# A change to a kernel

A Trainium2 kernel in raw Bass. Each change is traced through the code before it is run; then its result is given, and at the end why.

## The inputs

From the reference program:

~~~python
D_MODEL = 1024
BATCH = 1
SEQ = 1024
DEPTH = 2
GRID_W = 64
CTX_LEN = 256
HEAD_DIM = 64
ROPE_THETA = 10000.0
EPS = 1e-6
Q_BLOCK = 128
NEG_INF = -1e30
ATTN_SCALE = HEAD_DIM ** -0.5
A_HEADS = 8
A_KV_HEADS = 2
B_HEADS = 8
B_KV_HEADS = 2
B_WINDOW = 128
C_WIDTH = 512
C_CONV = 31
D_HEADS = 8
NA_KH = 8
NA_KW = 16
A_Q = A_HEADS * HEAD_DIM
A_KV = A_KV_HEADS * HEAD_DIM
B_Q = B_HEADS * HEAD_DIM
B_KV = B_KV_HEADS * HEAD_DIM
D_W = D_HEADS * HEAD_DIM
EVEN_WIDTHS = (A_Q, A_KV, A_KV, A_Q, B_Q, B_KV, B_KV, B_Q)
ODD_WIDTHS = (C_WIDTH, C_WIDTH, C_WIDTH, D_W, D_W, D_W, D_W)
EVEN_IN = sum(EVEN_WIDTHS)
ODD_IN = sum(ODD_WIDTHS)
EVEN_MIX = A_Q + B_Q
ODD_MIX = C_WIDTH + D_W
DEPTH_2 = 1
CHUNK = 64
N_MIXERS = 4
GLA_HEADS = 4
GLA_DK = (D_MODEL // 2) // GLA_HEADS
GLA_DV = D_MODEL // GLA_HEADS
GLA_GATE_RANK = 16
GLA_TAU = 16.0
GLA_IN = 2 * GLA_HEADS * GLA_DK + 2 * GLA_HEADS * GLA_DV + GLA_GATE_RANK
POOL_WINDOWS = (2, 4, 8, 16)
POOL_GROUPS = len(POOL_WINDOWS)
def setup_inputs(seed=0):
    out = dict(first_inputs(seed))
    for name, value in second_inputs(seed + 1).items():
        if name != "x":
            out[name + "_2"] = value
    return out
def setup_inputs(seed=0):
    import zlib
    import numpy as np
    out = dict(_drawn_inputs(seed))
    spreads = {}
    factors = {'mod_b': 3.976,
     'norm_g': 5.072,
     'a_q_gain': 8.0,
     'a_k_gain': 8.0,
     'b_sink': 8.0,
     'c_dw_b': 8.0,
     'c_ln_g': 7.54,
     'c_ln_b': 8.0,
     'd_rpb': 8.0,
     'ffn_norm_w_2': 4.266,
     'final_norm_w_2': 2.838,
     'gla_norm_w_2': 4.95,
     'ffn_conv_b_2': 4.321}
    for name, (base, spread) in spreads.items():
        noise = np.random.default_rng([zlib.crc32(name.encode()), seed]).standard_normal(out[name].shape)
        drawn = base * np.exp(spread * noise) if base else spread * noise
        out[name] = __import__('jax').numpy.asarray(drawn.astype(out[name].dtype))
    for name, factor in factors.items():
        out[name] = (out[name] * factor).astype(out[name].dtype)
    return out
~~~

## The kernel

This version passes the check below. Parts that the changes do not touch are left out, as marked.

~~~python
from contextlib import ExitStack
import concourse.bass as bass
from concourse import mybir
from concourse.alu_op_type import AluOpType as ALU
ACT = mybir.ActivationFunctionType
F32 = mybir.dt.float32
AX_X = mybir.AxisListType.X
P = 128
LAT, CTX, D = 1024, 256, 1024
TOK = LAT + CTX
KT = D // P
BANK = 512
# ... lines 13 to 87 left out
def group_plan(sizes):
    items = [(g, j) for g, n in enumerate(sizes) for j in range(n)]
    first = [sum(sizes[:g]) for g in range(len(sizes) + 1)]
    steps = [dict() for _ in range(len(items) + 24)]
    at = -1
    for n, (g, j) in enumerate(items):
        steps[n]["F"] = n
        at = max(at + 1, first[g + 1] + 3)
# ... lines 96 to 111 left out
    return items, first, steps
def program(nc, wall, wdown, wglr, wgate2, vec, xl_in, xc_in, consts, ropes, bmask, dmask, rpb, out):
    with ExitStack() as ctx:
# ... lines 115 to 340 left out
        c2_read = sem("up_blocks21_22_read")
        x_added = sem("residual_first_block22_part_added")
        c12_read = sem("up_block12_read")
        def slot(t):
            return (t % 2) * SLOT
        def tile(ph, kind, i=0):
            t = TINDEX[(ph, kind, i)]
            return t, slot(t)
        NORM_CTX = ("n0", "n1")
        X_BASE = {"n1": 0, "n2": 8, "n4": 16, "n5": 24}
        G_BASE = {"dk_ctx": 0, "cg_end": 10, "od_end": 24, "gla_end": 40}
        H_READY_OUT = 32
        RS_STEP = {"n1": 1, "n2": 2, "n4": 3, "n5": 4}
        SQU_BASE, b = {}, 0
        for name, n in [("n0", 7), ("n1", 6), ("ln", 3), ("n2", 6), ("n4", 6), ("n5", 6)]:
            SQU_BASE[name] = b
            b += n
        SQ_BASE, HN_BASE, H_BASE = {}, {}, {}
        sq_order = [("n0", 8), ("evA", 5), ("n1", 8), ("ln", 4), ("n2", 8), ("n4", 8), ("n5", 8)]
        b = 0
        for name, n in sq_order:
            SQ_BASE[name] = b
            b += n
        ms_order = [("n0", 1), ("evA", 5), ("n1", 1), ("ln", 1), ("n2", 1), ("n4", 1), ("n5", 1)]
        MS_BASE, b = {}, 0
        for name, n in ms_order:
            MS_BASE[name] = b
            b += n
        scale_q = DH ** -0.5
        MASK_PREV, MASK_NEXT = area(SCR + 6656, P), area(SCR + 6656 + P, P)
        DEN_ROWS = area(SCR + 6912, 2 * P)
        LOW = [XL[:, k, :] for k in range(KT)] + [area(SCR + 1024 * i, 1024) for i in range(6)]
        HIGH = [area(22016 + 4 * TOK + 1024 * i, 1024) for i in range(5)]
        XC_LOW, XC_HIGH = XC[:, 0:1024], XC[:, 1024:2048]
        def group_a(qt, ctx_q):
            c0 = (LAT if ctx_q else 0) + qt * P
            return {"q": (c0, c0 + P), "keys": [(i, None) for i in ((QT, QT + 1) if ctx_q else range(QT + 2))]}
        def group_b(qt, ctx_q):
            if ctx_q:
                return group_a(qt, True)
            near = [(qt - 1, MASK_PREV)] * (qt > 0) + [(qt, None)] + [(qt + 1, MASK_NEXT)] * (qt < QT - 1)
            return {"q": (qt * P, (qt + 1) * P), "keys": near + [(QT, None), (QT + 1, None)]}
        S_T, NM_BC, PV_O, MISC = 0, 4 * BANK, 6 * BANK, 7 * BANK
        ctx_lat = [(q, True) for q in range(2)] + [(q, False) for q in range(QT)]
        soft = {}
        for name, groups, ring, g_rows in (("A", [group_a(*x) for x in ctx_lat], LOW + HIGH, 0),
                                           ("B", [group_b(*x) for x in ctx_lat], LOW, 4)):
            items, first, plan = group_plan([len(gr["keys"]) for gr in groups])
            at = {"groups": groups, "items": items, "first": first, "plan": plan, "ring": ring[:-2], "sums": [XC_HIGH, ring[-1]],
                  "maxes": [XC_LOW, ring[-2]], "g_rows": g_rows,
                  "sink": name == "B"}
            for x in ("st", "filled", "maxed", "max_t", "reduced", "neg_max", "bcast", "shifted", "exped", "pooled",
                      "pv", "o_out", "den", "recip", "r_bcast", "mixed") + (("masked", "sink_out",) if name == "B" else ()):
                at[x] = sem(f"att{name}_{x}")
            at["g0"] = 0 if name == "A" else 10
            at["is_masked"] = [groups[g]["keys"][j][1] is not None for g, j in items]
            at["max_before"] = [first[g] - g for g in range(len(groups) + 1)]
            at["misc"] = []
            for st in plan:
                for half in range(2):
                    at["misc"] += [("MT", st[f"M{half}"], half)] if f"M{half}" in st else []
                at["misc"] += [("MIX", st["MIX"], 0)] if "MIX" in st else []
                at["misc"] += [("DEN", st["DEN"], 0)] if "DEN" in st else []
            soft[name] = at
        den_rows = sem("attention_denominators_in_sbuf")
# ... lines 406 to 414 stand in the diff
        def misc_free(at, use):
            i = at["misc"].index(use)
            if i == 0:
                return None
            kind, g, h = at["misc"][i - 1]
            return (at["reduced"], 2 * g + h + 1) if kind == "MT" else (at["recip" if kind == "DEN" else "mixed"], g + 1)
        PAIRS = QT * HEADS // 2
        WIDTH = D_LOCAL + CTX
        DP = [area(4096, 2, WIDTH), area(5888, 2, WIDTH), area(12800, 2, WIDTH)]
        DPT = area(14592, 2, 2 * WIDTH)
        BT = [XFLAT[:, 0:HEADS * D_LOCAL], area(7680, HEADS * D_LOCAL)]
        BT_MASK = [XFLAT[:, HEADS * D_LOCAL + s * D_LOCAL:HEADS * D_LOCAL + (s + 1) * D_LOCAL] for s in range(2)]
        RES_S = [area(26624 + i * BANK, BANK).rearrange("p (k m) -> p k m", k=4) for i in range(4)]
        EVO_S = [area(12288 + i * BANK, BANK).rearrange("p (k m) -> p k m", k=4) for i in range(4)]
        RES_T = [area(4096 + i * 2048, 2048).rearrange("p (k n) -> p k n", k=4) for i in range(4)]
        RES_IN = {"evO": (G[:, 0:4, 0:512], G[:, 0:4, 512:LAT], G[:, 4:8, 0:512], G[:, 4:8, 512:LAT]),
                  "odO": (CG[:, :, 0:512], CG[:, :, 512:LAT], DG[:, :, 0:512], DG[:, :, 512:LAT]),
                  "glaO": (GR[:, 0:4, 0:512], GR[:, 0:4, 512:LAT], GR[:, 4:8, 0:512], GR[:, 4:8, 512:LAT])}
        KQ_S = [RES_S, [XC[:, i * BANK:(i + 1) * BANK].rearrange("p (k m) -> p k m", k=4) for i in range(4)]]
        KQ_T = [area(28672 + i * 2048, 2048).rearrange("p (k n) -> p k n", k=4) for i in range(4)]
        KQ_IN = (HG[:, 0:4, 0:512], HG[:, 0:4, 512:LAT], HG[:, 4:8, 0:512], HG[:, 4:8, 512:LAT])
        KQ_WALL = (0, 2, 12, 14)
        GLR_PS = 6 * BANK
        OD_S = [area(34936 + i * BANK, BANK).rearrange("p (k m) -> p k m", k=4) for i in range(4)]
        def d_local(qt):
            return D_ROWS[qt] * GRID
        def d_tiles(qt):
            return (d_local(qt) + CTX) // P
        D_TB = [4 * BANK, 5 * BANK]
        d_scores = sem("grid_scores_ready")
        d_maxed = sem("grid_scores_masked_and_maxed")
        d_exped = sem("grid_probabilities_ready")
        d_t_ready = sem("grid_transposes_ready")
        d_t_free = [sem(f"grid_transposes{i}_copied") for i in range(2)]
        d_pv = sem("grid_values_ready")
        d_o_out = sem("grid_values_gated")
        d_recip = sem("grid_reciprocals_ready")
        d_r_bcast = sem("grid_reciprocals_broadcast")
        d_mixed = sem("grid_outputs_ready")
        x_saved = sem("residual_saved")
        x_store = nc.dram_tensor("residual_store", (P, KT, LAT), F32, kind="Internal").ap()
        def d_keys(qt, tile_no):
            near = d_local(qt) // P
            return D_BASE[qt] // 2 + tile_no if tile_no < near else QT + tile_no - near
        def d_chunk_tiles(qt, c):
            n = 4 if D_ROWS[qt] == 10 else 3
            return list(range(n * c, min(n * c + n, 2 * d_tiles(qt))))
        TB, OB = 6 * BANK, 7 * BANK
        MROW = area(14336, MOD0 * P)
        SC32 = area(20736, KT, 32)
        ROW_SUM = area(20736 + KT * 32, 2)
        def mod_rows(m, n=1):
            q, r = divmod(m, 4)
            b = (TB if q == 3 else tile("mod0", "mod")[1] + q * BANK) + r * P
            return ps[:, b:b + n * P]
        def ring_of(g):
            if g < MOD0:
                return g if g < WSLOTS else None
            r, i = g - (MOD0 - WSLOTS), g - GBASE["evO"]
            return r if i < 0 else r - 24 if i >= 32 else r - i + i // 4
        def in_ring_at(r):
            g = r + (MOD0 - WSLOTS)
            i = g - GBASE["evO"]
            return r if r < WSLOTS else g if i < 0 else g + 24 if i >= 8 else GBASE["evO"] + 4 * i
        def mod_weights(m):
# ... lines 480 to 498 left out
        def weights_done(g):
# ... lines 500 to 515 left out
            elif ph == "od" and 8 <= i < 12:
                return d_ctx, (i - 8) // 2 + 1
            elif ph == "od" and 2 <= i < 24:
                return u_u2, PAIR0["od"] + i // 2
            elif ph == "od":
                key = (ph, "cgl" if i == 0 else "cv", 0) if i < 2 else (ph, "v", TOK // P - 1)
            elif ph == "gla" and (i < 4 or 12 <= i < 16):
                return u_u2, PAIR0["gla"] + (i // 2 if i < 4 else i // 2 - 4) + 1
            elif ph == "gla" and i >= 16:
                return u_c12, PAIR0["glaR"] + (i - 16) // 2 + 1
            elif ph == "gla" and 4 <= i < 12 and i % 4 < 3:
                return v_used, (i - 4) // 4 * 3 + i % 4 + 1
            elif ph == "gla":
                key = (ph, "v", QT - 1) if i < 8 else (ph, "v", 2 * QT - 1)
            elif ph == "up":
                return (up_ready, i + 1) if i < 2 else (w_sums, 4 * (PAIR0["up"] + i // 2))
            elif ph in ("odO", "glaO") and i >= 2:
# ... lines 533 to 538 left out
        def _(sp):
# ... lines 540 to 547 left out
            for g in range(NW):
# ... lines 549 to 590 left out
                elif not 0 <= g - GBASE["evO"] < 32:
# ... lines 592 to 654 left out
        def _(pool):
# ... lines 656 to 678 left out
            def prob_sums(at):
                for n, (g, j) in enumerate(at["items"]):
# ... lines 681 to 860 left out
        def _(pe):
# ... lines 862 to 1104 left out
                    for x, i in enumerate(d_chunk_tiles(qt, c)):
                        a, i = divmod(i, d_tiles(qt))
                        o = D_TB[tg % 2] + x * P
                        mm = pe.transpose(ps[:, o:o + P], DP[u % 3][:, a, i * P:(i + 1) * P], IDENT)
                    mm.then_inc(d_t_ready, 1)
                def values(u):
                    qt, j = divmod(u, HEADS // 2)
                    for b in range(2):
                        pe.wait_ge(d_t_free[b], 2 * u + 2)
                    if j == 0 and qt:
                        pe.wait_ge(d_o_out, qt)
                    o = PV_O + j * P
                    tiles = d_tiles(qt)
                    for i in range(tiles):
                        kt = d_keys(qt, i)
                        for a in range(2):
                            h = 2 * j + a
                            mm = pe.matmul(ps[64 * a:64 * a + 64, o:o + P], DV[:, kt, h * DH:(h + 1) * DH],
                                           DPT[:, u % 2, (tiles * a + i) * P:(tiles * a + i + 1) * P],
                                           start=(j == 0 and i == 0), stop=(i == tiles - 1), skip_group_check=True)
                    mm.then_inc(d_pv, 1)
                def spread(g):
                    pe.wait_ge(d_recip, g + 1)
                    if g:
                        pe.wait_ge(d_mixed, g)
                    for x in range(4):
                        for half in range(2):
                            h = 2 * x + half
                            mm = pe.matmul(ps[64 * half:64 * half + 64, MISC + x * P:MISC + (x + 1) * P],
                                           ST[:, g % 4, 2, h:h + 1].to_broadcast([P, 64]), IDENT, start=True, stop=True)
                    mm.then_inc(d_r_bcast, 1)
                for s in range(PAIRS + 4):
                    t = s - 2
                    if 0 <= t < PAIRS:
                        transposes(t, 0)
                        transposes(t, 1)
                    if s < PAIRS:
                        scores(s)
                    if 0 <= t < PAIRS:
                        transposes(t, 2)
                        transposes(t, 3)
                    if 0 <= t - 1 < PAIRS:
                        values(t - 1)
                    if s >= 6 and s % 4 == 2:
                        spread(s // 4 - 1)
            def soft_attention(ph, at, tail_part, tail_parts):
                ring, groups, items, first = at["ring"], at["groups"], at["items"], at["first"]
                q1 = PAIR0[ph] + 1
                pe.wait_ge(c2_read, 2 * q1)
                pe.wait_ge(u_copied, 3 * q1)
                def misc_wait(*use):
                    w = misc_free(at, use)
                    if w:
                        pe.wait_ge(*w)
                def max_transposes(g, half):
                    if g == 0 and half == 0:
                        pe.wait_ge(gates_ready, 2 * q1 + 1)
                    pe.wait_ge(at["maxed"], at["max_before"][g + 1])
                    misc_wait("MT", g, half)
                    for x in range(4):
                        mm = pe.transpose(ps[:, MISC + x * P:MISC + (x + 1) * P],
                                          at["maxes"][g % 2][:, (4 * half + x) * P:(4 * half + x + 1) * P], IDENT)
                    mm.then_inc(at["max_t"], 1)
                def fill(n):
                    g, j = items[n]
# ... lines 1170 to 1176 stand in the diff
                    for half in range(2):
                        r = slice(64 * half, 64 * half + 64)
                        o = S_T + (2 * (n % 2) + half) * BANK
                        mm = pe.matmul(ps[:, o:o + BANK], QK[r, 4, kt * P:(kt + 1) * P], QK[r, 0:4, c0:c1],
                                       start=True, stop=True)
                    mm.then_inc(at["st"], 1)
                pe.wait_ge(qk_done, 5 if ph == "evA" else 10)
                pe.wait_ge(v_ready, 10 if ph == "evA" else 20)
                fill(0)
                for i, (st, ahead, behind) in enumerate(zip(at["plan"], at["plan"][1:] + [{}], [{}] + at["plan"])):
                    if "DEN" in behind:
                        g = behind["DEN"]
                        pe.wait_ge(den_rows, at["g0"] + g + 1)
                        for a in range(2):
                            mm = pe.transpose(ps[:, MISC + (2 + a) * P:MISC + (3 + a) * P], DEN_ROWS[:, a * P:(a + 1) * P], IDENT)
                        mm.then_inc(den_t, 1)
                    if "NB" in st:
                        g = st["NB"]
                        pe.wait_ge(at["neg_max"], g + 1)
                        if g == 0:
                            pe.wait_ge(c12_read, q1 + 1)
                            pe.wait_ge(u_copied, 3 * q1 + 3)
                        if g:
                            pe.wait_ge(at["shifted"], first[g])
                        for h in range(HEADS):
                            mm = pe.transpose(ps[:, NM_BC + h * P:NM_BC + (h + 1) * P],
                                              ST[:, g % 4, 1, h:h + 1].to_broadcast([P, P]), IDENT)
                        mm.then_inc(at["bcast"], 1)
                    if "F" in ahead:
                        fill(ahead["F"])
                    for half in range(2):
                        if f"M{half}" in st:
                            max_transposes(st[f"M{half}"], half)
                    if "PV" in st:
                        n = st["PV"]
                        g, j = items[n]
                        kt = groups[g]["keys"][j][0]
                        pe.wait_ge(at["exped"], n + 1)
                        if j == 0 and g:
                            pe.wait_ge(at["o_out"], g)
                        p = ring[n % len(ring)]
                        for kv in range(2):
                            for half in range(2):
                                r = slice(64 * half, 64 * half + 64)
                                o = PV_O + 256 * kv
                                heads = p[:, kv * BANK:(kv + 1) * BANK].rearrange("p (x a q) -> p x a q", x=2, a=2)[:, :, half, :]
                                mm = pe.matmul(ps[r, o:o + 256], VE[:, kt, 64 * kv:64 * kv + 64], heads,
                                               start=(j == 0 and kv == 0), stop=(j == len(groups[g]["keys"]) - 1),
                                               skip_group_check=True)
                        mm.then_inc(at["pv"], 1)
                    if "MIX" in st:
                        g = st["MIX"]
                        pe.wait_ge(at["recip"], g + 1)
                        misc_wait("MIX", g, 0)
                        for x in range(4):
                            for half in range(2):
                                h = 2 * x + half
                                mm = pe.matmul(ps[64 * half:64 * half + 64, MISC + x * P:MISC + (x + 1) * P],
                                               ST[:, g % 4, 2, h:h + 1].to_broadcast([P, 64]), IDENT, start=True, stop=True)
                        mm.then_inc(at["r_bcast"], 1)
                    if "DEN" in st:
                        g = st["DEN"]
                        pe.wait_ge(at["pooled"], at["max_before"][g + 1])
                        misc_wait("DEN", g, 0)
                        for x in range(4):
                            mm = pe.matmul(ps[32 * x:32 * x + 32, MISC:MISC + 2 * P], ONES[:, 0:32],
                                           at["sums"][g % 2][:, 2 * x * P:2 * (x + 1) * P], start=True, stop=True)
                        mm.then_inc(at["den"], 1)
                    i -= len(items)
# ... lines 1246 to 1252 stand in the diff
            def q_part(x):
                mm = product_part(("evB", "qk", 0), even_weight("evB", "q0"), hrow, x, PARTS[x])
                if x == len(PARTS) - 1:
                    mm.then_inc(ps_ready, 1)
            def grow(k, c, n):
                return G[:, k, c:c + n]
            def output_part(x):
                if x == 0:
                    pe.wait_ge(soft["A"]["mixed"], 10)
                    pe.wait_ge(soft["B"]["mixed"], 6)
                product_part(("evO", "res", 1), GBASE["evO"] + 4, grow, x, EARLY_PARTS[x])
            even_half("evA", True)
            soft_attention("evA", soft["A"], q_part, len(PARTS))
            pe.wait_ge(soft["A"]["mixed"], 10)
            even_half("evB", False)
            soft_attention("evB", soft["B"], output_part, len(EARLY_PARTS))
            pe.wait_ge(soft["B"]["mixed"], 10)
            def even_output_pairs():
                g11, _, g21, g22 = RES_IN["evO"]
                t1, t2, t3, t4 = RES_T
                s1, s2, s3, s4 = EVO_S
                q0 = PAIR0["evO"]
                def last_product(q):
                    pe.wait_ge(c2_read, 2 * q + 1)
                    block_product(evo_banks(q)[2], s4, g22, False).then_inc(u_c12, 1)
                for q in range(q0, q0 + RES_PAIRS):
                    j = q - q0
                    w2, w1 = output_weight("evO", 2 * j + 2), output_weight("evO", 2 * j + 3)
                    a1, a2 = W[:, ring_of(w1) % WSLOTS], W[:, ring_of(w2) % WSLOTS]
                    b0, b1, b2 = evo_banks(q)
                    wait_weight(w2)
                    wait_weight(w1)
                    if j:
                        pe.wait_ge(c11_read, q)
                    for x, w in enumerate((a2, a1)):
                        for k in range(KT):
                            mm = pe.matmul(EV_CTX[:, x * CTX:(x + 1) * CTX], w[:, k, :], G[:, k, LAT:TOK],
                                           start=(x == 0 and k == 0), stop=(k == KT - 1), skip_group_check=True)
                    mm.then_inc(gate_ctx, 1)
                    if j < 2:
                        wait_slot(TINDEX[("evO", "res", 0)] + j + 2)
                    else:
                        pe.wait_ge(c2_read, 2 * (q - 2) + 2)
                        pe.wait_ge(u_copied, 3 * (q - 2) + 3)
                    block_product(b1, a1[:, 4:8, :], g21, True)
                    block_product(b0, a1[:, 0:4, :], g11, True).then_inc(u_c11, 1)
                    late_modulation(8 + 3 * (1 + 2 * j), 3)
                    if j:
                        last_product(q - 1)
                    else:
                        pe.wait_ge(h_sums, SUMS0["evO"] + 4)
                    pe.wait_ge(w_sums, 4 * q + 1)
                    if j >= 2:
                        pe.wait_ge(c12_read, q - 1)
                    block_product(b2, s1, t1, True)
                    pe.wait_ge(u_copied, 3 * q + 1)
                    pe.wait_ge(w_sums, 4 * q + 4)
                    block_product(b0, s2, t2, False).then_inc(u_u2, 1)
                    late_modulation(8 + 3 * (2 + 2 * j), 3)
                    pe.wait_ge(c11_read, q + 1)
                    block_product(b1, a2[:, 4:8, :], t4, True)
                    pe.wait_ge(u_copied, 3 * q + 2)
                    block_product(b0, s3, t3, False).then_inc(u_u3, 1)
                last_product(q0 + RES_PAIRS - 1)
# ... lines 1317 to 1535 left out
            def r_part(n):
# ... lines 1537 to 1545 left out
                elif product == 1:
# ... lines 1547 to 1553 left out
                elif product == 2:
# ... lines 1555 to 1560 left out
                elif product == 3:
# ... lines 1562 to 1567 left out
                elif product == 4:
# ... lines 1569 to 1571 left out
                elif product == 5:
# ... lines 1573 to 1660 left out
            for j in range(UP_PAIRS):
# ... lines 1662 to 1669 left out
                elif j == 1:
# ... lines 1671 to 1748 left out
        def _(act):
# ... lines 1750 to 1799 left out
            def even_half(ph, first):
# ... lines 1801 to 1810 left out
                            root("evA", m - 1, RS)
                    else:
                        act.activation(QK[:, m, :], ps[:, o:o + TOK], ACT.Copy,
                                       scale=scale_q if m < 4 else 1.0).then_inc(ps_free[t % 2], 1)
                        act.wait_ge(ps_free[t % 2], t // 2 + 1)
                        act.nop().then_inc(raw_ready, 1)
                for i in range(TOK // P):
                    t, o = ready(ph, "v", i)
                    if i == 0 and not first:
                        act.wait_ge(soft["A"]["pv"], len(soft["A"]["items"]))
                    act.activation(VE[:, i, :], ps[:, o:o + P], ACT.Copy).then_inc(ps_free[t % 2], 1)
                    act.wait_ge(ps_free[t % 2], t // 2 + 1)
                    act.nop().then_inc(v_ready, 1)
                if first:
                    root("evA", 4, RS)
                for j in range(2):
                    q = PAIR0[ph] + j
                    first_gate, second_gate = ev_gates(ph, j)
                    b0, b1, b2 = ev_banks(j)
                    m = (0 if first else 4) + 2 * j
                    act.wait_ge(u_c11, q + 1)
                    act.activation(first_gate[:, 0:512], b0, ACT.Copy).then_inc(u_copied, 1)
                    if j:
                        act.wait_ge(c12_read, q)
                        act.activation(ev_gates(ph, 0)[0][:, 0:LAT], ev_gates(ph, 0)[0][:, 0:LAT], ACT.Silu).then_inc(gates_ready, 1)
                    act.wait_ge(gate_ctx, q + 1)
                    act.activation(second_gate[:, LAT:TOK], EV_CTX[:, 0:CTX], ACT.Silu)
                    act.activation(first_gate[:, LAT:TOK], EV_CTX[:, CTX:2 * CTX], ACT.Silu)
                    act.wait_ge(u_u2, q + 1)
                    act.activation(first_gate[:, 512:LAT], b0, ACT.Copy).then_inc(u_copied, 1)
                    act.activation(second_gate[:, 512:LAT], b2, ACT.Copy).then_inc(p5_copied, 1)
                    act.wait_ge(u_u3, q + 1)
                    act.activation(second_gate[:, 0:512], b1, ACT.Copy).then_inc(u_copied, 1)
                    act.wait_ge(c2_read, 2 * q + 2)
                    act.activation(second_gate[:, 0:LAT], second_gate[:, 0:LAT], ACT.Silu).then_inc(gates_ready, 1)
                act.wait_ge(c12_read, PAIR0[ph] + 2)
                act.activation(ev_gates(ph, 1)[0][:, 0:LAT], ev_gates(ph, 1)[0][:, 0:LAT], ACT.Silu).then_inc(gates_ready, 1)
            def grid_attention():
                act.wait_ge(x_saved, 16 * (KT // 2))
                def exp(u, a):
                    g, h = u // 4, 2 * (u % 4) + a
                    act.wait_ge(d_maxed, 2 * u + a + 1)
                    p = DP[u % 3][:, a, 0:d_local(g) + CTX]
                    act.activation(p, p, ACT.Exp, bias=ST[:, g % 4, 1, h:h + 1], accum_out=ST[:, g % 4, 2, h:h + 1])\
                       .then_inc(d_exped, 1)
                def copy(u, c):
                    tg = 4 * u + c
                    tiles = d_chunk_tiles(u // (HEADS // 2), c)
                    first, n = tiles[0] * P, len(tiles) * P
                    act.wait_ge(d_t_ready, tg + 1)
                    if c == 1 and u >= 2:
                        act.wait_ge(d_pv, u - 1)
                    act.activation(DPT[:, u % 2, first:first + n], ps[:, D_TB[tg % 2]:D_TB[tg % 2] + n], ACT.Copy)\
                       .then_inc(d_t_free[tg % 2], 1)
                for s in range(PAIRS + 4):
                    if 0 <= s - 1 < PAIRS:
                        exp(s - 1, 0)
                    if 0 <= s - 2 < PAIRS:
                        copy(s - 2, 1)
                    if 0 <= s - 1 < PAIRS:
                        exp(s - 1, 1)
                    if 0 <= s - 2 < PAIRS:
                        copy(s - 2, 2)
            def soft_attention(at):
                ring, items = at["ring"], at["items"]
# ... lines 1876 to 1886 stand in the diff
                                act.wait_ge(at["pv"], n - len(ring) + 1)
                                act.wait_ge(at["pooled"], pooled_upto(at, n - len(ring)))
                            o = S_T + 2 * (n % 2) * BANK
                            act.activation(ring[n % len(ring)], ps[:, o:o + 2 * BANK], ACT.Copy).then_inc(at["filled"], 1)
                    if "DEN" in st:
                        g = st["DEN"]
                        act.wait_ge(at["den"], g + 1)
                        act.activation(DEN_ROWS, ps[:, MISC:MISC + 2 * P], ACT.Copy).then_inc(den_rows, 1)
                    if at["sink"] and "NB" in st:
                        g = st["NB"]
                        act.wait_ge(at["neg_max"], g + 1)
                        act.activation(ST[:, g % 4, 3, :], ST[:, g % 4, 3, :], ACT.Exp).then_inc(at["sink_out"], 1)
                    if "B" in (st if at["sink"] else behind):
                        n = (st if at["sink"] else behind)["B"]
                        act.wait_ge(at["shifted"], n + 1)
                        p = ring[n % len(ring)]
                        act.activation(p, p, ACT.Exp).then_inc(at["exped"], 1)
            even_half("evA", True)
            soft_attention(soft["A"])
            even_half("evB", False)
            soft_attention(soft["B"])
            squares("n1")
            root("n1", 0, RT[:, 0:TOK // P])
            act.wait_ge(mod_ready, 2)
            modulate(1, 8)
            t, o = ready("od", "cgl")
            act.activation(SG, ps[:, o:o + LAT], ACT.Sigmoid).then_inc(sig_ready, 1)
            act.wait_ge(sig_ready, 1)
            act.nop().then_inc(ps_free[t % 2], 1)
            def finish(kind, x):
                if kind == "conv":
                    act.activation(x, x, ACT.Sigmoid).then_inc(sig_ready, 1)
                elif kind == "dq":
                    act.activation(x, x, ACT.Copy, scale=scale_q).then_inc(g_ready, 1)
                else:
                    act.activation(x, x, ACT.Silu).then_inc(g_ready, 1)
            for q in range(PAIR0["od"], PAIR0["od"] + OD_PAIRS):
                j = q - PAIR0["od"]
                kind, first, second = od_pair(q)
                b = [x * BANK for x in pair_banks(q)]
                act.wait_ge(u_c11, q + 1)
                if kind == "dg":
                    act.wait_ge(u_done, 4)
                act.activation(first[:, 0:512], ps[:, b[0]:b[0] + BANK], ACT.Copy).then_inc(u_copied, 1)
                if j and od_pair(q - 1)[0] in ("dq", "cg", "dg"):
                    act.wait_ge(c12_read, q)
                    finish(*od_pair(q - 1)[0:2])
                act.wait_ge(u_u2, q + 1)
                act.activation(first[:, 512:LAT], ps[:, b[0]:b[0] + BANK], ACT.Copy).then_inc(u_copied, 1)
                act.wait_ge(u_u3, q + 1)
                if kind == "conv":
                    act.wait_ge(u_done, j + 1)
                act.activation(second[:, 0:512], ps[:, b[0]:b[0] + BANK], ACT.Copy).then_inc(u_copied, 1)
                if kind == "dk":
                    act.wait_ge(d_ctx, (j - 3) + 1)
                    i = 2 * (j - 3)
                    act.activation(DK[:, i:i + 2, LAT:TOK], ps[:, b[1]:b[1] + BANK].rearrange("p (a n) -> p a n", a=2), ACT.Copy)\
                       .then_inc(g_ready, 1)
                else:
                    act.wait_ge(c2_read, 2 * q + 2)
                    finish(kind, second)
            def evac(key, dst, n, func=ACT.Copy, scale=1.0):
                t, o = ready(*key)
                act.activation(dst, ps[:, o:o + n], func, scale=scale).then_inc(ps_free[t % 2], 1)
# ... lines 1951 to 2103 left out
        def _(dve):
# ... lines 2105 to 2327 left out
                    tg = 4 * u + c
                    tiles = d_chunk_tiles(u // (HEADS // 2), c)
                    first, n = tiles[0] * P, len(tiles) * P
                    dve.wait_ge(d_t_ready, tg + 1)
                    if c == 0 and u >= 2:
                        dve.wait_ge(d_pv, u - 1)
                    dve.tensor_copy(DPT[:, u % 2, first:first + n], ps[:, D_TB[tg % 2]:D_TB[tg % 2] + n])\
                       .then_inc(d_t_free[tg % 2], 1)
                def bias_and_maximum(u, a):
                    g, h = u // 4, 2 * (u % 4) + a
                    o = S_T + 2 * a * BANK
                    cls, near = D_CLASS[g], d_local(g)
                    p = DP[u % 3][:, a, :]
                    mx, nm = ST[:, g % 4, 0, h:h + 1], ST[:, g % 4, 1, h:h + 1]
                    if a == 0:
                        dve.wait_ge(d_scores, u + 1)
                        if u >= 3:
                            dve.wait_ge(d_t_ready, 4 * (u - 3) + 4)
                    dve.wait_ge(bias_ready, cls * HEADS + h + 1)
                    link(dve.tensor_tensor_reduce(p[:, 0:near], ps[:, o:o + near],
                                                  BT[cls % 2][:, h * D_LOCAL:h * D_LOCAL + near], 1.0, -3e38,
                                                  ALU.add, ALU.max, mx))
                    link(dve.tensor_tensor_reduce(p[:, near:near + CTX], ps[:, o + near:o + near + CTX], ZERO, 1.0, mx,
                                                  ALU.add, ALU.max, nm))
                    dve.tensor_scalar(nm, nm, -1.0, None, ALU.mult).then_inc(d_maxed, 1)
                def gated(g):
                    return DG[:, :, g * P:(g + 1) * P]
                for s in range(PAIRS + 5):
                    if s >= 7 and s % 4 == 3:
                        g = s // 4 - 1
                        dve.wait_ge(d_pv, 4 * g + 4)
                        dve.tensor_tensor(gated(g), ps[:, PV_O:PV_O + BANK].rearrange("p (m q) -> p m q", m=4), gated(g), ALU.mult)\
                           .then_inc(d_o_out, 1)
                        dve.wait_ge(d_o_out, g + 1)
                        dve.wait_ge(d_r_bcast, g + 1)
                        dve.tensor_tensor(gated(g), ps[:, MISC:MISC + BANK].rearrange("p (m q) -> p m q", m=4), gated(g), ALU.mult)\
                           .then_inc(d_mixed, 1)
                    if s >= 6 and s % 4 == 2:
                        g = s // 4 - 1
                        dve.wait_ge(d_exped, 8 * g + 8)
                        dve.reciprocal(ST[:, g % 4, 2, :], ST[:, g % 4, 2, :]).then_inc(d_recip, 1)
                    if 0 <= s - 2 < PAIRS:
                        copy(s - 2, 0)
                    if s < PAIRS:
                        bias_and_maximum(s, 0)
                    if 0 <= s - 2 < PAIRS:
                        copy(s - 2, 3)
                    if s < PAIRS:
                        bias_and_maximum(s, 1)
            link(dve.tensor_scalar(NSINK[:, :], vcol("sink", 0, 8), -1.0, None, ALU.mult))
            def soft_attention(at):
                ring, groups, items, first = at["ring"], at["groups"], at["items"], at["first"]
                def mixed_in(g):
                    c0, c1 = groups[g]["q"]
                    return G[:, at["g_rows"]:at["g_rows"] + 4, c0:c1]
                def subtract(n):
                    g, j = items[n]
                    if j == 0:
                        dve.wait_ge(at["bcast"], g + 1)
                    p = ring[n % len(ring)]
                    dve.tensor_tensor(p, ps[:, NM_BC:NM_BC + 1024], p, ALU.add).then_inc(at["shifted"], 1)
                def maximum(n):
                    g, j = items[n]
                    if j == 0:
# ... lines 2392 to 2398 stand in the diff
                            dve.wait_ge(at["max_t"], 2 * g - 2)
                        one = ring[(n - 1) % len(ring)]
                    else:
                        dve.wait_ge(at["maxed"], at["max_before"][g] + j - 1)
                        one = top
                    dve.tensor_tensor(top, ps[:, o:o + 2 * BANK], one, ALU.max).then_inc(at["maxed"], 1)
                for st in at["plan"]:
                    if "OE" in st:
                        g = st["OE"]
                        gv = mixed_in(g)
                        if g == 0:
                            dve.wait_ge(gates_ready, 8 if at["sink"] else 4)
                        dve.wait_ge(at["pv"], first[g + 1])
                        dve.tensor_tensor(gv, ps[:, PV_O:PV_O + BANK].rearrange("p (m q) -> p m q", m=4), gv, ALU.mult)\
                           .then_inc(at["o_out"], 1)
                    if "RC" in st:
                        g = st["RC"]
                        r = ST[:, g % 4, 2, :]
                        dve.wait_ge(den_t, at["g0"] + g + 1)
                        den = ps[:, MISC + 2 * P:MISC + 4 * P].rearrange("p (a x r) -> p x a r", a=2, x=4)[:, :, :, 0]
                        if at["sink"]:
                            dve.wait_ge(at["sink_out"], g + 1)
                            link(dve.scalar_tensor_tensor(r, ST[:, g % 4, 3, :], 1.0, den, ALU.min, ALU.add))
                            dve.reciprocal(r, r).then_inc(at["recip"], 1)
                        else:
                            dve.reciprocal(r, den).then_inc(at["recip"], 1)
                    for half in range(2):
                        if f"R{half}" not in st:
                            continue
                        g = st[f"R{half}"]
                        four = slice(4 * half, 4 * half + 4)
                        nm = ST[:, g % 4, 1, four]
                        by_key = ps[:, MISC:MISC + BANK].rearrange("p (h k) -> p h k", h=4)
                        dve.wait_ge(at["max_t"], 2 * g + half + 1)
                        if at["sink"]:
                            raw = ps[:, MISC:MISC + 4]
                            link(dve.tensor_reduce(raw, by_key, AX_X, ALU.max, negate=True))
                            dve.tensor_tensor(ST[:, g % 4, 3, four], raw, V[:, VOFF["sink"]:VOFF["sink"] + HEADS][:, four], ALU.add)
                            dve.tensor_tensor(nm, raw, NSINK[:, four], ALU.min).then_inc(at["reduced"], 1)
                        else:
                            dve.tensor_reduce(nm, by_key, AX_X, ALU.max, negate=True).then_inc(at["reduced"], 1)
                        if half == 0:
                            continue
                        dve.wait_ge(at["reduced"], 2 * g + 2)
                        dve.engine_nop().then_inc(at["neg_max"], 1)
                    if "OM" in st:
                        g = st["OM"]
                        gv = mixed_in(g)
                        dve.wait_ge(at["r_bcast"], g + 1)
                        dve.wait_ge(at["o_out"], g + 1)
                        dve.tensor_tensor(gv, ps[:, MISC:MISC + BANK].rearrange("p (m q) -> p m q", m=4), gv, ALU.mult)\
                           .then_inc(at["mixed"], 1)
                    if "F" in st and at["is_masked"][st["F"]]:
                        n = st["F"]
                        g, j = items[n]
                        o = S_T + 2 * (n % 2) * BANK
                        s = ps[:, o:o + 2 * BANK].rearrange("p (h q) -> p h q", h=HEADS)
                        dst = s
                        if j == 0:
                            dst = ring[n % len(ring)].rearrange("p (h q) -> p h q", h=HEADS)
                            if n >= len(ring):
                                dve.wait_ge(at["pv"], n - len(ring) + 1)
                                dve.wait_ge(at["pooled"], pooled_upto(at, n - len(ring)))
                        dve.wait_ge(at["st"], n + 1)
                        dve.tensor_tensor(dst, s, groups[g]["keys"][j][1].unsqueeze(1).to_broadcast([P, HEADS, P]), ALU.add)\
                           .then_inc(at["masked"], 1)
# ... lines 2465 to 2572 left out
            def residual(ph, gated, next_norm):
# ... lines 2574 to 2604 left out
                elif ph in PAIR0:
# ... lines 2606 to 2884 left out
def kernel(**inputs):
# ... lines 2886 to 2888 left out
    x = {k: np.asarray(v) for k, v in inputs.items()}
# ... lines 2890 to 2896 left out
    at = 0
# ... lines 2898 to 2957 left out
    arrays = {k: np.ascontiguousarray(v) for k, v in arrays.items()}
    nc = bacc.Bacc("TRN2", target_bir_lowering=False, num_devices=1)
    args = {k: nc.dram_tensor(f"in_{k}", v.shape, F32, kind="ExternalInput").ap() for k, v in arrays.items()}
    out = nc.dram_tensor("out", (P, KT, LAT), F32, kind="ExternalOutput").ap()
    program(nc, **args, out=out)
    got = run(nc, [{f"in_{k}": v for k, v in arrays.items()}], core_ids=[0]).results[0]["out"]
    return got.transpose(1, 0, 2).reshape(D, LAT).T[None]
~~~

## The check

Each version is built for the chip and then run in the instruction-level simulator with its race detector on. The run must end, and the outputs must be finite and agree with the reference within bounds. A version can fail by a data race, a semaphore race, a deadlock, NaN or inf, wrong values, a read of memory that it has not written, or a refusal by the build. The simulator fills memory that was never written with NaN and refuses most reads of bytes that still belong to an earlier tile.

## Change 1, to the kernel above

~~~diff
--- before.py
+++ after.py
@@ -406,9 +406,6 @@
         den_t = sem("attention_denominators_transposed")
         def in_ring(at, n):
             return at["filled"], n + 1
-        def scores_read(at, n):
-            g, j = at["items"][n]
-            return (at["maxed"], at["max_before"][g] + j) if j else in_ring(at, n)
         def pooled_upto(at, n):
             g, j = at["items"][n]
             return at["max_before"][g] + max(j, 1)
@@ -1170,7 +1167,7 @@
                     kt = groups[g]["keys"][j][0]
                     c0, c1 = groups[g]["q"]
                     if n >= 2:
-                        pe.wait_ge(*scores_read(at, n - 2))
+                        pe.wait_ge(*in_ring(at, n - 2))
                     if n == 1:
                         pe.wait_ge(c12_read, q1)
                         pe.wait_ge(c2_read, 2 * q1 + 2)
@@ -1246,7 +1243,7 @@
                     if i >= 0:
                         if i == 0:
                             for n in (len(items) - 2, len(items) - 1):
-                                pe.wait_ge(*scores_read(at, n))
+                                pe.wait_ge(*in_ring(at, n))
                         steps = len(at["plan"]) - len(items)
                         for x in range(tail_parts * i // steps, tail_parts * (i + 1) // steps):
                             tail_part(x)
@@ -1876,11 +1873,15 @@
                 for st, behind in zip(at["plan"] + [{}], [{}] + at["plan"]):
                     if "F" in st:
                         n = st["F"]
-                        if at["is_masked"][n]:
+                        g, j = items[n]
+                        if j:
+                            act.wait_ge(at["maxed"], at["max_before"][g] + j)
+                        elif at["is_masked"][n]:
                             act.wait_ge(at["masked"], sum(at["is_masked"][:n + 1]))
                         else:
                             act.wait_ge(at["st"], n + 1)
                         if at["is_masked"][n] and items[n][1] == 0:
+                            act.wait_ge(at["filled"], n)
                             act.nop().then_inc(at["filled"], 1)
                         else:
                             if n >= len(ring):
@@ -2392,7 +2393,10 @@
                         return
                     o = S_T + 2 * (n % 2) * BANK
                     top = at["maxes"][g % 2]
-                    dve.wait_ge(*in_ring(at, n))
+                    if at["is_masked"][n]:
+                        dve.wait_ge(at["masked"], sum(at["is_masked"][:n + 1]))
+                    else:
+                        dve.wait_ge(at["st"], n + 1)
                     if j == 1:
                         dve.wait_ge(*in_ring(at, n - 1))
                         if g >= 2:
~~~

### Trace

1. The diff, hunk by hunk.
- Hunk 1 deletes `scores_read`. `in_ring` stays.
- Hunk 2: in `fill(n)`, PE waits on `filled` >= n-1 before rewriting the two PSUM banks at `S_T + 2*(n%2)*BANK`.
- Hunk 3: at tail step `len(items)`, PE waits on `filled` for the last two items.
- Hunk 4: ACT's ring fill waits on `maxed` when j > 0. A masked j = 0 item adds a wait `filled >= n` before its nop.
- Hunk 5: DVE `maximum(n)` waits on `masked` or `st` instead of `filled >= n+1`.
- No buffer, bank, shape or operand changes.

2. Does ACT's count name the right increment? `max_before[g] = first[g] - g`, and each group of L keys issues L-1 maxima, because j = 0 returns.
- Attention A has 2, 2, 10, 10... keys, so `first` is 0, 2, 4, 14, 24 and `max_before` is 0, 1, 2, 11, 20.
- Item 1 (g 0, j 1) waits for 1, the first maximum. Item 3 waits for 1+1 = 2.
- Item 4 (j 0) waits for `st` 5. Item 5 waits for 3, and the third maximum is item 5's.
- Item 13 (j 9) waits for 11. The last, item 83 (g 9, j 9), waits for 74-9... with first[9] = 74, max_before = 65, giving 74 = 84-10.

The counts are exact.

3. Can ACT and DVE now meet in one score bank? DVE reads item n, increments `maxed` on completion, and only then does ACT's `act.activation(ring[...], ps[:, o:o+2*BANK])` start.
- For j = 0 unmasked, DVE never reads the bank.
- For j = 0 masked, DVE reads it and ACT only issues a nop.
- For j > 0 masked, DVE adds in place, waits for its own `masked`, takes the maximum, then ACT copies.
- While ACT copies item n-1, DVE may read item n, but those are banks 0-1 against 2-3. `subtract` reads banks 4-5.

The PSUM rule of the Trainium skill, that two engines must not touch one bank and quadrant at once, reads included, is kept.

4. Is the PE refill safe with `filled` alone? fill(n) reuses item n-2's banks. `filled` >= n-1 means ACT's copy of n-2 completed, and for j > 0 that copy followed DVE's maximum. For a masked j = 0 item the nop follows `masked`, so DVE's read is over. Example: fill(2) waits `filled` 1, the copy of item 0. fill(7) waits `filled` 6, the copy of item 5, after maximum 3. Both readers are covered by the single count.

5. Can the nop raise `filled` too early? The nop is a sequencer instruction, and the Trainium skill's PSUM page says such an increment can fire while prior engine work is still in flight. In B, item 8 (g 3, j 0, masked) follows item 7's activation. ACT now waits `masked`, then `filled` >= 8, so items 0 to 7 have all incremented, and then the nop makes 9. Item 9's activation is queued after the nop and makes 10. Each value of `filled` is reached by one increment only, so no semaphore race comes from it.

6. The lost `filled` wait in `maximum`: who orders ACT's ring write before DVE uses the ring?
- For j = 1, `one = ring[(n-1)%len(ring)]` keeps `dve.wait_ge(*in_ring(at, n - 1))`. That also still places the first write of `top` after all earlier ACT work.
- For `subtract(n)`, DVE rewrites ring[n] in place, and its only wait is `bcast` >= g+1 at j = 0. Does that imply item L = first[g+1]-1 was copied?
- PE issues NB after the fills of earlier steps. By step s it has issued fill(s), which waited for item s-2. So any NB at step L+2 or later is enough.
- B starts at `max(at + 1, first[g+1] + 3)`, or L+4 at the earliest. The lines that place NB are left out. NB follows two max transposes and their reductions, which need maximum(L) at step L, so L+2 or later is the natural place.
- For the last group no fill remains. Hunk 3's waits at step `len(items)` = 84, i.e. L+1, cover items 82 and 83, ahead of an NB at 85 or later.

On that placement, `filled` → PE wait → `bcast` → DVE is a chain of real waits.

7. Ring reuse: A has 19-2 = 17 slots. ACT's fill of item 17 still waits `pv` >= 1 and `pooled`. Item 0's PV follows exp and subtract, and DVE's read as `one` precedes those. B has 14-2 = 12 slots with the same waits. Unaltered, and the ACT write only moves later.

8. Is there a cycle at the start? PE fill(0), fill(1) → DVE at step 1: waits `st` 2 and `filled` 1 (ACT item 0, waiting only `st` 1) → maximum 1 → ACT item 1 → PE fill(3). No cycle. In B item 8: DVE mask → ACT nop → item 9 `st`, `filled` 9 → maximum → ACT copy. That also advances.

9. Is there a cycle in the middle? ACT F(s) now waits for DVE's step s, which runs OE, RC, R and OM first.
- Old masked items in B already made ACT wait for DVE's step s. In A this is new, and A's exp is one step late (`behind`), so item b's exp comes after F(b+1).
- A cycle needs OE, or OM through PE's PV-then-MIX order, at DVE step b+1 to depend on the exp of item b.
- For item 13, B is at step 26 (17+9) and its exp is in ACT step 27. A stall needs OE at 27. With OE at 28 or later, DVE reaches maximum(27) freely.
- R waits for M, which PE issues before PV. RC waits for `den_t`, transposed in the step after DEN, from `den_rows` of the DEN step.
- The offsets of PV, OE, MIX and OM are in the omitted part of `group_plan`. The deferred exp makes an OE only one step behind B unlikely, and the 24 spare steps leave room.

10. Old dependency PE → `maxed` → `filled` becomes `filled` → `maxed`: the same pair of events in reverse. PE waits for no step it did not wait for already. Any use of `scores_read` in omitted lines would raise a name error; both printed uses are replaced.

11. Weighing: counts, banks, nop increment and ring ownership close on printed waits. The riskiest new access is `subtract`'s in-place write of the ring without a direct `filled` wait. It is closed by fill's `pe.wait_ge(*in_ring(at, n - 2))` and the tail waits ahead of `bcast`. The remaining risks are a deadlock in A through unseen plan offsets, then a race if NB came too early. The forecast is a pass.

Verdict before the run: it passes the check (chance of passing: 83 in 100).

### Result

The version passed the check. It also gave the right result on a Trainium2 chip.

## Why change 1 passed

A near version failed with a semaphore race:

~~~text
SemaphoreRace: Activation (I-10125) increments semaphore 225:attB_filled from 8 to 9 and is not ordered after PE (I-3679)'s wait for it >= 8, which can be met by Activation (I-10119) (incremented it to 8) and also by this update: on hardware the wait may pass after either.
~~~

From that version to this one:

~~~diff
--- before.py
+++ after.py
@@ -1882,4 +1882,5 @@
                             act.wait_ge(at["st"], n + 1)
                         if at["is_masked"][n] and items[n][1] == 0:
+                            act.wait_ge(at["filled"], n)
                             act.nop().then_inc(at["filled"], 1)
                         else:
~~~

The easiest place to break is the bare increment `act.nop().then_inc(at["filled"], 1)` for a masked first key. In B the groups have 2, 2, 4 and 5 keys first, so item 8 (g 3, j 0) is masked and takes this path right after item 7's activation. The PSUM page says a nop's increment waits only for dispatch of earlier engine work, so it can overtake that activation.

The near version lacks `act.wait_ge(at["filled"], n)`, and its message shows the result: PE's wait for `attB_filled` >= 8 could be met by I-10119 or by I-10125. That wait is likely fill(9)'s `pe.wait_ge(*in_ring(at, n - 2))`, with n - 2 = 7. A pass on the nop would let PE rewrite item 7's banks while ACT may still be reading them. With the added line the nop needs `filled` >= 8 first, so 8 comes only from item 7's copy.

In the kernel before the change, `maximum` waited on `in_ring(at, n)`, and the nop waited on `masked` from the same DVE stream. That likely ordered it, but the calls to `maximum` are left out. The change removes that wait and moves PE to `filled`. An increment that a wait did not count but that could also meet it must be ordered after that wait or after the increments that the wait counted; in the near version the nop's increment was ordered after neither.

The trace in hindsight. The forecast was right. Step 5 decided it: it named item 8, the nop and the wait `filled` >= 8, the values in the near version's message. Its counts, and those of steps 2, 4 and 7, hold on recount.

Step 6 has one false phrase: the `in_ring` wait places the write of `top` "after all earlier ACT work". For B item 9, `filled` 9 comes from the nop, which is sure only of `filled` 8. An `ACT.Exp` queued between item 7's copy and the nop is not covered.

Steps 6 and 9 rested on the left-out lines of `group_plan`, for NB, PV, OE and OM, and "unlikely" in step 9 was a guess. The passing run settles that no deadlock or reported race arose in the simulator. The chip run gave the right result.

To carry over. When a change moves a consumer onto a semaphore that a nop also increments, or removes another engine's wait on it, check that the nop's increment is still ordered after the preceding engine instruction's own increment, or else after the waits which that increment is meant to meet.
